# A change to a kernel

A Trainium2 kernel in raw Bass. Each change is traced through the code before it is run; then its result is given, and at the end why.

## The inputs

From the reference program:

~~~python
D_MODEL = 1024
BATCH = 1
SEQ = 256
DEPTH = 2
CHUNK = 64
Q_BLOCK = 128
D_MIX = D_MODEL
N_GROUPS = 4
GROUP_WIDTH = D_MIX // N_GROUPS
HEAD_DIM = 64
GROUP_HEADS = GROUP_WIDTH // HEAD_DIM
MLA_Q_LORA = D_MODEL // 4
MLA_KV_LORA = D_MODEL // 8
MLA_NOPE = HEAD_DIM
MLA_ROPE = HEAD_DIM // 2
MLA_V = HEAD_DIM
ROPE_BASE = 10000.0
DIFF_QK = HEAD_DIM // 2
IDX_HEADS = 8
IDX_DIM = 32
TOPK_MAX = 256
CONV_WIDTH = 3
NUM_BUCKETS = 32
MAX_DISTANCE = 128
N_BIAS_HEADS = 2 * GROUP_HEADS + GROUP_HEADS
NORM_EPS = 1e-6
NEG = -1e30
IN_COLS = sum(w for _, w in IN_SPLITS)
GRID_W = 64
CTX_LEN = 256
WIN_H = 8
WIN_W = 16
HD_A = 64
H_A = D_MODEL // 2 // HD_A
H_B = 4
DV_B = D_MODEL // 2 // H_B
DK_B = DV_B // 2
MLSTM_CHUNK = 64
HD_C = 128
H_C = D_MODEL // HD_C
KV_C = max(H_C // 4, 1)
ROPE_THETA = 10000.0
N_EXPERTS = 16
EXP_PER_GROUP = N_EXPERTS // N_GROUPS
TOP_K = 2
D_FF_EXPERT = D_MODEL // 2
N_EVEN = (DEPTH + 1) // 2
N_ODD = DEPTH // 2
D_MIX_2 = H_A * HD_A + H_B * DV_B
def setup_inputs(seed=0):
    out = dict(first_inputs(seed))
    for name, value in second_inputs(seed + 1).items():
        if name != "x":
            out[name + "_2"] = value
    return out
def setup_inputs(seed=0):
    import zlib
    import numpy as np
    out = dict(_drawn_inputs(seed))
    spreads = {}
    factors = {'mla_qa_g': 4.393,
     'mla_kva_g': 2.927,
     'na_q_norm_g_2': 4.927,
     'na_k_norm_g_2': 8.0,
     'na_rpb_2': 64.0,
     'gqa_q_norm_g_2': 8.0,
     'gqa_k_norm_g_2': 7.853}
    for name, (base, spread) in spreads.items():
        noise = np.random.default_rng([zlib.crc32(name.encode()), seed]).standard_normal(out[name].shape)
        drawn = base * np.exp(spread * noise) if base else spread * noise
        out[name] = __import__('jax').numpy.asarray(drawn.astype(out[name].dtype))
    for name, factor in factors.items():
        out[name] = (out[name] * factor).astype(out[name].dtype)
    return out
~~~

## The kernel

This version passes the check below. Parts that the changes do not touch are left out, as marked.

~~~python
import math
from contextlib import ExitStack
import numpy as np
import concourse.bass as bass
from concourse import mybir
F32 = mybir.dt.float32
ALU = mybir.AluOpType
ACT = mybir.ActivationFunctionType
AX = mybir.AxisListType.X
P = 128
D = 1024
KC = D // P
S = 256
T2 = 2 * S
# ... lines 15 to 17 left out
NEG = -1e30
GONE = -3e38
HEADS = 4
# ... lines 21 to 57 left out
for _n, _w in (("ident", P), ("rot1", P), ("rot2", P), ("halves", P), ("share", 1), ("ones", P), ("late", P), ("early", P),
# ... lines 59 to 79 left out
def constants():
    t = np.zeros((P, CONST_W), np.float32)
    def put(name, a):
        lo, hi = CONST[name]
        t[:a.shape[0], lo:hi] = a
    i = np.arange(P)
    put("ident", np.eye(P))
# ... lines 87 to 108 left out
    put("late", 1e30 * (i[:, None] > i[None, :]))
    put("early", 1e30 * (i[:, None] < i[None, :]))
    diag = np.where((i[:, None] < 64) & (i[None, :] >= 64), NEG, 0.0)
    put("chunk", np.concatenate([diag, np.zeros((P, P)), diag], 1))
# ... lines 113 to 136 left out
def build(nc, dr, const_d, out_d, bias_d, rpb_d, ada_d, xrow_d, yrow_d):
    with ExitStack() as ctx:
        def sb(name, shape):
            return ctx.enter_context(nc.sbuf_tensor(name, shape, F32))
        def sem(name):
            return ctx.enter_context(nc.semaphore(name))
# ... lines 143 to 175 left out
        def phase():
            at = [0]
            def take(*shape):
                n = int(np.prod(shape))
                lo = at[0]
                at[0] += n
                assert at[0] <= ARENA, at[0]
                v = arena[:, lo:lo + n]
                if len(shape) == 2:
                    v = v.rearrange("p (a b) -> p a b", a=shape[0])
                if len(shape) == 3:
                    v = v.rearrange("p (a b c) -> p a b c", a=shape[0], b=shape[1])
                return v
            return take
# ... lines 190 to 193 left out
        def cst(name, rows=P):
            lo, hi = CONST[name]
            return const[0:rows, lo:hi]
        ident = cst("ident")
# ... lines 198 to 207 left out
        widx = t1(NB, 8)
        shifted = t1(12 * S)
        t1 = phase()
        t1(12 * S + 2 * 512 + 768 + 256 + 1024 + 512 + 2048 + 5 * 512 + 256 + 16)
        conv_b, conv_c, conv_h = (t1(2, S) for _ in range(3))
        v_a, v_b, v_c = (t1(NB, S) for _ in range(3))
        relu = t1(2, 512)
        index = t1(3 * P)
        taken = t1(8)
        unsel = t1(3 * P)
        probs_m = t1(2, 3 * P)
        kr_and_ki = t1(2 * KC * P)
        kr_w = kr_and_ki[:, 0:KC * P].rearrange("p (k c) -> p k c", k=KC)
        ki_w = kr_and_ki[:, KC * P:].rearrange("p (k c) -> p k c", k=KC)
        o_sq = t1(2 * S)
        barred = kr_and_ki[:, 0:HEADS * 3 * P].rearrange("p (h k) -> p h k", h=HEADS)
        rel_row = arena[0:12, ARENA - 3 * P:ARENA]
        x_in = arena[:, 8192:8192 + 4096].rearrange("p (s b d) -> p s b d", s=2, b=NB)
        h1 = h_t[:, 0:KC * S].rearrange("p (c t) -> p c t", c=KC)
        y1 = h_t[:, KC * S:2 * KC * S].rearrange("p (c t) -> p c t", c=KC)
        h2 = h_t[:, :].rearrange("p (c t) -> p c t", c=KC)
        t2 = phase()
        nq_t, nk_t = t2(4, T2), t2(4, T2)
        nv = t2(4, 512)
        no_bias = t2(S)
        near = t2(NAH, 6 * GRID)
        head_sq = t2(2, T2)
        mq_t, mk_t = t2(2, T2), t2(2, T2)
        mv = t2(4, 4 * 129)
        near_raw = arena[:, ARENA - NAH * 6 * GRID:ARENA]
        t3 = phase()
        t3(4 * T2)
# ... lines 240 to 245 stand in the diff
        g_abs, g_soft = t3(4, 16), t3(4, 16)
        g_in, g_lf = t3(4, 36), t3(4, 36)
        row_store = sb("row_store", [P, 5, T2])
        i_row, f_row, s_row, c_row, m_row = (row_store[0:36, k, :] for k in range(5))
        ada_in = row_store[0:2 * 6 * KC, 0:DEPTH, :].rearrange("r l (q p) -> r l q p", q=4)
        col = t3(4, 2, 36)
        wgt_of = [t3(4, T2), h_t[:, 0:4 * T2].rearrange("p (j t) -> p j t", j=4)]
        qk_of = [t3(4, T2), h_t[:, 4 * T2:8 * T2].rearrange("p (j t) -> p j t", j=4)]
        den = sb("den", [P, 2, 2])
        t4 = phase()
        gq_t = t4(8, S)
        gk_t = t4(2, T2)
        gv = t4(4, S)
        g_sq = t4(2, T2)
        raw = t4(2, T2)
        rsin = t4(2, T2)
        yo_t = t4(8, S)
        t5 = phase()
        h_tok = t5(4, D)
        y_two = t5(4, D)
        x_rows = t5(D)
        xg_t = t5(KC, P)
        silu_t, act_s = t5(FF), t5(FF)
        act_t = t5(4, P)
        y_rows = t5(D)
        score, sel, pick, work = (t5(4, EXPERTS) for _ in range(4))
        spread = t5(4, EXPERTS)
        row_f = t5(2, 4)
        part = t5(2, 4)
        most = t5(1)
        logit_t = y_two[:, 0, 0:T2]
        count = t5(EXPERTS)
# ... lines 278 to 292 left out
        bank = {f: [ctx.enter_context(nc.psum_tensor(f"ps_{f}{i}", [P, 512], F32)) for i in range(2)] for f in FAM}
        filled = {f: sem(f"{f}_filled") for f in FAM}
        drained = {f: sem(f"{f}_drained") for f in FAM}
# ... lines 296 to 308 left out
        vector_step = sem("vector_step")
        scalar_step = sem("scalar_step")
        x_ready = sem("x_ready")
        sq_ready = sem("sq_ready")
        xn_ready = sem("xn_ready")
        h_ready = sem("h_ready")
        rep_ready = sem("rep_ready")
        lora_sq_ready = sem("lora_sq_ready")
        lora_ready = sem("lora_ready")
        krot_ready = sem("krot_ready")
        qrot_ready = sem("qrot_ready")
        relu_used = sem("relu_used")
        unsel_ready = sem("unsel_ready")
        barred_ready = sem("barred_ready")
        bias1_ready = sem("bias1_ready")
        rel_row_ready = sem("rel_row_ready")
        max_ready = sem("max_ready")
        probs_scaled = sem("probs_scaled")
        y_ready = sem("y_ready")
        ada_used = sem("ada_used")
        o_sq_ready = sem("o_sq_ready")
        lam_ready = sem("lam_ready")
        lam_exped = sem("lam_exped")
        cond_zeroed = sem("cond_zeroed")
        cond_ready = sem("cond_ready")
        ada_stored = [sem(f"ada_stored{i}") for i in range(2)]
        ada_loaded = [sem(f"ada_loaded{l}") for l in range(DEPTH)]
        ada_summed = sem("ada_summed")
        mod_ready = sem("mod_ready")
        near_ready = sem("near_ready")
        head_sq_ready = sem("head_sq_ready")
        head_ready = sem("head_ready")
        gate_abs_ready = sem("gate_abs_ready")
# ... lines 342 to 348 stand in the diff
        zeros_ready = sem("zeros_ready")
        zeroed = sem("zeroed")
        scattered = sem("scattered")
        x_loaded = sem("x_loaded")
        y_stored = sem("y_stored")
        gathered = [sem(f"gathered{t}") for t in range(4)]
        first_ready = sem("first_ready")
        part_ready = sem("part_ready")
        weighted = sem("weighted")
        mixed = sem("mixed")
        of_zeroed, of_weights, of_x, of_pe, of_act, of_dve, of_stored = (
            [sem(f"of_{n}{l}") for l in range(2)]
            for n in ("zeroed", "weights", "x", "pe", "act", "dve", "stored"))
        stream = []
        def k_cols(w, c0, n, k=KC):
            return w.rearrange("(k p) n -> p k n", p=P)[:, :, c0:c0 + n]
        def slot_view(buf, k, n, base=0):
            return ring[:, buf, base:base + k * n].rearrange("p (k n) -> p k n", k=k)
        def add(*parts):
            stream.append(parts)
        def modulation_weights(layer, lo, hi):
            for c in range(lo, hi):
                add(((0, KC, 256), k_cols(dr["ada_w_2"][layer], 256 * c, 256)))
        PROJ1 = [("a_cq", 256), ("a_ckv", 160), ("c_kidx", 40), ("c_qidx", 256), ("b_q", 256), ("b_k", 256),
                 ("b_v", 256), ("a_gate", 256), "uq", "ukv", ("b_gate", 256), ("c_q", 256), ("c_k", 256),
                 ("c_v", 256), "mod", ("c_gate", 256), ("d_b", 256), ("d_c", 256), ("d_h", 256), "mod", ("d_gate", 256)]
        for l in range(DEPTH):
            at = 12 * l
            for item in PROJ1:
                if item == "mod":
                    modulation_weights(0, at, at + 2)
                    at += 2
# ... lines 381 to 421 left out
        mark = {}
        slot_end = {}
        FIRST = EXPERTS * CAP[0]
        STEPS = 2 * HEADS
        BESIDE = range(STEPS - 2, STEPS + 4)
# ... lines 427 to 461 left out
        def _(pe):
            use = {f: 0 for f in FAM}
            slot = [0]
            def claim(f):
                k = use[f]
                use[f] += 1
                if k >= 2:
                    pe.wait_ge(drained[f], k - 1)
                return bank[f][k % 2]
            def weights():
# ... lines 472 to 479 left out
            def chain(out, pairs, ready=None):
                for i, (w, a) in enumerate(pairs):
                    if ready:
                        ready(i)
                    last = pe.matmul(out, w, a, start=(i == 0), stop=(i == len(pairs) - 1))
                return last
            def feature_major(h, n, t0=0, ready=None):
                buf = weights()
# ... lines 488 to 501 left out
            def token_major(h, blocks):
                buf = weights()
# ... lines 504 to 515 left out
            def norm(h, n):
# ... lines 517 to 519 left out
                def pairs(lo, hi):
                    for q in range(lo, hi):
# ... lines 522 to 524 left out
                    if hi == 4:
# ... lines 526 to 528 left out
            def quarter_sum(out, sq, k):
                q = 32 * (k % 4)
                return pe.matmul(out[q:q + 32, :], cst("ones")[:, 0:32], sq, start=(k < 4), stop=(k >= 4))
            def sum_quarters(n):
# ... lines 533 to 535 left out
                pe.matmul(b[:, 0:n], cst("share").to_broadcast([P, P]), root[:, 1, 0:n], start=True, stop=True
# ... lines 537 to 542 left out
            def out_projection(h, n, slot_out):
                for i in range(4):
                    slot_out(slot_view(weights(), KC, 256))
# ... lines 546 to 552 left out
            def x_turned(s):
                for c in range(0, KC, 2):
                    b = claim("turn")
                    for cc in range(2):
                        for t in range(NB):
                            lo = cc * S + t * P
                            last = pe.transpose(b[:, lo:lo + P], x_in[:, s, t, (c + cc) * P:(c + cc + 1) * P], ident)
# ... lines 560 to 563 left out
            pe.transpose(b[:, 0:ROWS_A], rows_a[0:ROWS_A, :], ident[0:ROWS_A, 0:ROWS_A]).then_inc(filled["turn"], 1)
            def later_setup():
                pe.wait_ge(later_loaded, SETUP_B)
                b = claim("proj")
                pe.matmul(b[0:12, 0:3 * P], rel_tab[:, :], cst("bucket", 32), start=True, stop=True
# ... lines 569 to 571 left out
                pe.transpose(b[:, 0:ADA_ROWS], rows_b[0:ADA_ROWS, :], ident[0:ADA_ROWS, 0:ADA_ROWS]).then_inc(filled["turn"], 1)
# ... lines 573 to 575 left out
            def modulation():
                b = claim("proj")
                for half in range(2):
                    w = slot_view(weights(), KC, 256)
# ... lines 580 to 592 left out
            def attention(units, beside=(), extra=None):
# ... lines 594 to 596 left out
                for i in range(n + 2):
                    if i < n:
                        units[i][0]()
                    if 1 <= i <= n:
# ... lines 601 to 604 left out
                        for j in range(nk):
                            last = pe.transpose(b[:, j * P:(j + 1) * P], probs[:, u % 2, j * P:(j + 1) * P], ident)
# ... lines 607 to 624 left out
            for l in range(DEPTH):
                feature_major(h1, S, ready=mixer_input())
                buf = weights()
# ... lines 628 to 634 left out
                buf = weights()
# ... lines 636 to 650 left out
                pe.matmul(b[:, 0:S], cst("rot1"), ckv_kr[:, 1, :], start=True, stop=True).then_inc(filled["outp"], 1)
                pe.wait_ge(lora_sq_ready, l + 1)
                b = claim("proj")
                chain(b[:, 0:S], [(cst("ones"), lora_sq[:, k, :]) for k in range(2)])
                chain(b[:, S:2 * S], [(cst("ones"), lora_sq[:, 2, :])]).then_inc(filled["proj"], 1)
# ... lines 656 to 669 left out
                if l == 0:
                    pe.wait_ge(bias_loaded, 16)
                    for h in range(0, 12, 2):
                        b = claim("proj")
                        chain(b[:, :], [(cst("flip"), shifted[:, h * S:(h + 2) * S])]).then_inc(filled["proj"], 1)
                    mark["bias"] = use["proj"]
# ... lines 676 to 678 left out
                buf = weights()
# ... lines 680 to 689 left out
                buf = weights()
# ... lines 691 to 703 left out
                pe.matmul(b[:, 0:S], cst("rot1"), qr_raw, start=True, stop=True).then_inc(filled["outp"], 1)
# ... lines 705 to 749 left out
                def subln():
                    pe.wait_ge(o_sq_ready, l + 1)
                    b = claim("proj")
                    chain(b[:, :], [(cst("halves"), o_sq)]).then_inc(filled["proj"], 1)
# ... lines 754 to 766 left out
            def modulation_turned(l):
                pe.wait_ge(ada_summed, l + 1)
                b = claim("outp")
                pe.transpose(b[:, 0:12 * KC], ada_in[:, l, 0, :], ident[0:12 * KC, 0:12 * KC]).then_inc(filled["outp"], 1)
# ... lines 771 to 773 left out
            for c in range(0, NAH * 6 * GRID, 512):
                b = claim("outp")
                chain(b[:, :], [(cst("flip"), near_raw[:, c:c + 512])]).then_inc(filled["outp"], 1)
# ... lines 777 to 779 left out
            def head_sums(sel, buf):
# ... lines 781 to 783 left out
                chain(b[:, :], [(cst(sel), buf[:, (head_n[0] - 1) % 2, :])]).then_inc(filled["proj"], 1)
                mark["head", head_n[0]] = use["proj"]
            for c in range(8):
                if c % 2 == 0:
                    w = slot_view(weights(), KC, 256)
# ... lines 789 to 800 left out
            w = slot_view(weights(), KC, 16)
# ... lines 802 to 839 left out
            attention(units, range(1, 3 * NAH, 4))
            feature_major(h2, T2)
            pe.wait_ge(gate_ready, 1)
            for g in (g_in, g_lf):
                b = claim("proj")
                for t in range(4):
                    last = pe.matmul(b[0:36, t * P:(t + 1) * P], g[:, t, :], ident, start=True, stop=True)
                last.then_inc(filled["proj"], 1)
            mark["rows"] = use["proj"]
            token_major(h2, 4)
            token_major(h2, 4)
            feature_major(h2, T2)
            feature_major(h2, T2)
            k_m = use["proj"]
            pe.wait_ge(scan_ready, 1)
            b = claim("proj")
            for t in range(4):
                for q, r in enumerate((c_row, s_row)):
                    lo = (2 * t + q) * 36
                    last = pe.matmul(b[:, lo:lo + 36], r[:, t * P:(t + 1) * P], ident[0:36, 0:36], start=True, stop=True)
            last.then_inc(filled["proj"], 1)
            got("proj", k_m)
            step_done = {}
            def products(h):
                p0 = 64 * (h % 2)
                for j in range(4):
                    q0 = 0 if j < NB else S
                    b = claim("proj")
                    chain(b[:, q0:T2], [(mk_t[p0:p0 + 64, h // 2, j * P:(j + 1) * P], mq_t[p0:p0 + 64, h // 2, q0:T2])]
                          ).then_inc(filled["proj"], 1)
                mark["qk", h] = use["proj"]
            def running_max(i):
# ... lines 872 to 884 stand in the diff
                pe.wait_ge(wgt_masked, i + 1)
                for i0 in (0, 2):
                    b = claim("outp")
                    for t in (i0, i0 + 1):
                        last = chain(b[:, (t - i0) * 129:(t - i0 + 1) * 129],
                                     [(wgt_of[i % 2][:, j, t * P:(t + 1) * P], mv[:, j, h * 129:(h + 1) * 129])
                                      for j in SEEN[d][t]])
                    last.then_inc(filled["outp"], 1)
# ... lines 893 to 903 stand in the diff
                if 0 <= h < HEADS and i % 2 == 0:
                    got("outp", mark["pv", 2 * h + 1])
                    b = claim("turn")
                    for t in range(4):
                        last = pe.transpose(b[:, t * P:(t + 1) * P], hacc[:, t, h * P:(h + 1) * P], ident)
                    last.then_inc(filled["turn"], 1)
                    mark["hturn", h] = use["turn"]
                if h >= 1 and i % 2 == 0:
                    head_sums("ones", head_sq)
                if i in BESIDE:
                    modulation()
            pe.wait_ge(head_ready, 12)
            def slot_out(w):
                for c in range(2):
                    b = claim("outp")
                    chain(b[:, :], [(w[:, k, c * P:(c + 1) * P], nq_t[:, k, :] if k < 4 else ym_t[:, k - 4, :])
                                    for k in range(KC)]).then_inc(filled["outp"], 1)
            mark["x_even"] = use["outp"] + 8
            out_projection(h2, T2, slot_out)
            def experts(l):
                n = T2 if l == 0 else S
                t0 = T2 - n
                h = h_t[:, 0:KC * n].rearrange("p (c t) -> p c t", c=KC)
                ready = mixer_input()
                b = claim("proj")
                for k in range(KC):
                    q = 32 * (k % 4)
                    ready(k)
                    last = pe.matmul(b[q:q + 32, 0:n], router_w[:, k, :], h[:, k, :], start=(k < 4), stop=(k >= 4))
                last.then_inc(filled["proj"], 1)
                k_logit = use["proj"]
                for t in range(n // P):
                    for c in range(0, KC, 4):
                        b = claim("proj")
                        for j in range(4):
                            last = pe.transpose(b[:, j * P:(j + 1) * P], h[:, c + j, t * P:(t + 1) * P], ident)
                        last.then_inc(filled["proj"], 1)
                    if t == 0:
                        got("proj", k_logit)
                        b = claim("proj")
                        for u in range(n // P):
                            last = pe.matmul(b[:, u * EXPERTS:(u + 1) * EXPERTS], logit_t[:, u * P:(u + 1) * P],
                                             cst("quarters"), start=True, stop=True)
# ... lines 947 to 951 left out
                else:
                    for t in range(NB):
                        for c in range(0, KC, 4):
                            b = claim("proj")
                            for j in range(4):
                                last = pe.transpose(b[:, j * P:(j + 1) * P], x_t[:, c + j, S + t * P:S + (t + 1) * P], ident)
                            last.then_inc(filled["proj"], 1)
                    for c in range(0, KC, 4):
                        b = claim("proj")
                        for j in range(4):
                            g = mod[:, l, 5 * KC + c + j, 0:1].to_broadcast([P, P])
                            last = pe.matmul(b[:, j * P:(j + 1) * P], g, ident, start=True, stop=True)
# ... lines 964 to 968 left out
                chain(b[:, 0:ne], [(cst("before"), chosen)])
                chain(b[:, ne:2 * ne], [(cst("ones"), chosen)]).then_inc(filled["score"], 1)
# ... lines 971 to 992 left out
                def rows_turned(e):
                    pe.wait_ge(x_loaded, 16 * (EXPERTS - 1) * l + 16 * e)
                    for q in range(2):
                        b = bank["turn"][(t0 + q) % 2]
                        for j in range(4):
                            turned = (b[:, j * cap:(j + 1) * cap], x_rows[0:cap, (4 * q + j) * P:(4 * q + j + 1) * P],
                                      ident[0:cap, 0:cap])
# ... lines 1000 to 1026 left out
                def act_turned(e):
                    pe.wait_ge(drained["score"], s0 + 1 + 2 * e)
                    b = bank["score"][(s0 + 1) % 2]
                    for j in range(wide // P):
                        last = pe.transpose(b[:, j * P:(j + 1) * P], act_s[:, j * P:(j + 1) * P], ident)
# ... lines 1032 to 1072 left out
                with pe.If(pe.value_load(most_i[0:1, l:l + 1], min_val=0, max_val=n) > CAP[l]):
                    wv = [slot_view((n0 + c) % RING, 4, FF) for c in range(RING)]
                    def tile(i, first=False):
                        pe.wait_ge(of_weights[l], 96 + 96 * i)
                        pe.wait_ge(of_x[l], 16 + 16 * i)
                        for q in range(2):
                            for j in range(4):
                                last = pe.transpose(bank["turn"][q][:, j * P:(j + 1) * P],
                                                    x_rows[:, (4 * q + j) * P:(4 * q + j + 1) * P], ident)
# ... lines 1082 to 1087 left out
                        for j in range(4):
                            last = pe.transpose(bank["score"][1][:, j * P:(j + 1) * P], act_s[:, j * P:(j + 1) * P], ident)
# ... lines 1090 to 1102 left out
                for t in range(n // P if l == 0 else 0):
                    pe.wait_ge(mixed, 4 * l + t + 1)
                    for c in range(0, KC, 4):
                        b = claim("turn")
                        for j in range(4):
                            last = pe.transpose(b[:, j * P:(j + 1) * P], h_tok[:, t, (c + j) * P:(c + j + 1) * P], ident)
# ... lines 1109 to 1121 left out
            for c in range(6):
                if c < 4:
                    feature_major(h2, S, S, ready if c == 0 else None)
                else:
                    if c == 4:
                        w = slot_view(weights(), KC, 256)
# ... lines 1128 to 1136 left out
                chain(b[:, :], [(cst("rot2"), raw[:, c % 2, :])]).then_inc(filled["outp"], 1)
# ... lines 1138 to 1163 left out
        def _(act):
            use = {f: 0 for f in FAM}
            steps = [0]
            def take(f):
                k = use[f]
                use[f] += 1
                act.wait_ge(filled[f], k + 1)
                return bank[f][k % 2]
# ... lines 1172 to 1175 left out
            def evac(out, func=ACT.Copy, n=512, **kw):
                b = take("proj")
# ... lines 1178 to 1186 left out
            def rms_root(n):
                evac(root[:, 1, 0:n], n=n)
                evac(root[:, 0, 0:n], ACT.Sqrt, n, scale=1.0 / D, bias=EPS)
# ... lines 1190 to 1195 left out
            def later_setup():
                b = take("proj")
                act.activation(rel_row, b[0:12, 0:3 * P], ACT.Copy).then_inc(drained["proj"], 1)
                act.wait_ge(lam_ready, 1)
                act.activation(lam_exp[:, :], lam_sum[:, :], ACT.Exp).then_inc(lam_exped, 1)
# ... lines 1201 to 1212 left out
            def softmax(regions, maps=1, sign=1.0):
# ... lines 1214 to 1217 left out
                for m in range(maps):
                    b = take("score")
# ... lines 1220 to 1222 left out
                    for r, (lo, hi) in enumerate(regions):
                        q = 2 * m + r
                        ins = act.activation(dst[:, lo:hi], b[:, lo:hi], ACT.Exp, scale=sign, bias=negmax[:, u % 2, q:q + 1],
# ... lines 1226 to 1236 left out
            for l in range(DEPTH):
# ... lines 1238 to 1245 left out
                b = take("proj")
                act.activation(kidx_t, b[:, 0:S], ACT.Copy)
                act.activation(widx.rearrange("p a b -> p (a b)"), b[:, S:S + 16], ACT.Copy, scale=IDX_SCALE
# ... lines 1249 to 1252 left out
                b = take("proj")
                act.activation(root[:, 0, 0:S], b[:, 0:S], ACT.Sqrt, scale=1.0 / 256, bias=EPS)
                act.activation(root[:, 0, S:2 * S], b[:, S:2 * S], ACT.Sqrt, scale=1.0 / 128, bias=EPS
                               ).then_inc(drained["proj"], 1)
                evac(bq_t, scale=DIFF_SCALE)
                for j in range(8):
# ... lines 1259 to 1261 left out
                    b = take("score")
# ... lines 1263 to 1271 left out
                evac(qn_t, scale=MLA_SCALE)
                evac(qr_raw, n=S, scale=MLA_SCALE)
# ... lines 1274 to 1276 left out
                evac(sq_t, scale=DSA_SCALE)
# ... lines 1278 to 1286 left out
                warm_up(ACT.Exp)
                two = [(0, P), (P, 3 * P)]
                for i in range(3 * HEADS):
# ... lines 1290 to 1296 left out
                    if i == 2 * HEADS - 1:
                        evac(root[:, 0, :], ACT.Sqrt, scale=1.0 / 64, bias=EPS)
# ... lines 1299 to 1302 left out
            def shift(h, l, which, n):
                for i, s in enumerate((1, 0) if n == T2 else (0,)):
                    for c in range(KC):
# ... lines 1306 to 1308 left out
                        ins = act.activation(v, v, ACT.Identity, scale=gain[:, l, which, s, c:c + 1],
                                             bias=mod[:, l, 24 * which + c, s:s + 1])
# ... lines 1311 to 1316 left out
            def head_root(i, width, scale=True):
                if i >= 2:
                    act.wait_ge(head_ready, i - 1)
                evac(root[:, i % 2, :], ACT.Sqrt, scale=1.0 / width if scale else 1.0, bias=EPS if scale else EPS * width)
# ... lines 1321 to 1323 left out
            for c in range(9):
                if c < 8:
                    b = take("proj")
# ... lines 1327 to 1337 left out
            for c in range(2):
                evac(mq_t[:, c, :], scale=64 ** -0.5)
            warm_up(ACT.Exp)
# ... lines 1341 to 1345 left out
            step(act.activation(g_soft, g_abs, ACT.Exp, scale=-1.0))
            act.activation(g_soft, g_soft, ACT.Ln, bias=1.0).then_inc(gate_soft_ready, 1)
            for c in range(2):
                evac(mk_t[:, c, :])
            for r in (i_row, f_row):
                b = take("proj")
                act.activation(r, b[0:36, :], ACT.Copy).then_inc(drained["proj"], 1)
            mv4 = mv.rearrange("p b (h c) -> p b h c", h=HEADS)
            for s in range(2):
                for t in (0, 2):
                    b = take("proj")
                    act.activation(mv4[:, t:t + 2, 2 * s:2 * s + 2, 0:P],
                                   b[:, :].rearrange("p (b h c) -> p b h c", b=2, h=2), ACT.Copy
                                   ).then_inc(drained["proj"], 1)
            for c in range(4):
                evac(mo_t[:, c, :], ACT.Sigmoid)
            b = take("proj")
            bv = b[:, 0:288].rearrange("p (t q r) -> p t q r", t=4, q=2)
            act.activation(col[:, :, 0, :], bv[:, :, 0, :], ACT.Copy)
            act.activation(col[:, :, 1, :], bv[:, :, 1, :], ACT.Exp, scale=-1.0).then_inc(drained["proj"], 1)
            act.wait_ge(drained["proj"], use["proj"])
            def products(h):
                if h >= 2:
                    act.wait_ge(wgt_masked, 2 * h - 2)
                for j in range(4):
                    q0 = 0 if j < NB else S
                    b = take("proj")
                    act.activation(qk_of[h % 2][:, j, q0:T2], b[:, q0:T2], ACT.Copy).then_inc(drained["proj"], 1)
            def weights(i):
                h, d = i // 2, i % 2
                r = 32 * d + h
                wgt = wgt_of[i % 2]
# ... lines 1378 to 1391 stand in the diff
            for i in range(STEPS + 4):
                h = i // 2 - 1
                if h >= 1 and i % 2 == 1:
                    head_root(8 + h - 1, P)
                if i - 1 in BESIDE:
                    modulation_out()
                if i + 1 < STEPS:
                    if (i + 1) % 2 == 0:
                        products((i + 1) // 2)
                    weights(i + 1)
                if 0 <= h < HEADS and i % 2 == 1:
                    act.wait_ge(drained["turn"], mark["hturn", h])
                    head_square(ym_t[:, h, :], head_sq)
            modulation_out()
            def experts(l, wait):
                n = T2 if l == 0 else S
                h = h_t[:, 0:KC * n].rearrange("p (c t) -> p c t", c=KC)
                squares(h, T2 - n, n, wait)
                rms_root(n)
                shift(h, l, 1, n)
                warm_up(ACT.Sigmoid)
                evac(logit_t[:, 0:n], n=n)
                for t in range(n // P):
                    for c in range(0, KC, 4):
                        b = take("proj")
                        act.activation(h_tok[:, t, :].rearrange("p (k a) -> p k a", k=KC)[:, :, 16 * c:16 * c + 64],
                                       b[:, :].rearrange("p (a k) -> p k a", k=KC), ACT.Copy).then_inc(drained["proj"], 1)
                    if t == 0:
                        evac(score[:, 0:n // P, :], ACT.Sigmoid, n // P * EXPERTS)
                if l == 1:
                    for t in range(NB):
                        for c in range(0, D, 512):
                            evac(out_tok[:, t, c:c + 512])
# ... lines 1425 to 1478 left out
                for t in range(n // P):
                    act.wait_ge(gathered[t], 32 * l + 32)
                    act.activation(h_tok[:, t, :], h_tok[:, t, :], ACT.Identity, scale=part[:, 0, t:t + 1]
# ... lines 1482 to 1488 left out
            for c in range(6):
                b = take("proj")
# ... lines 1491 to 1494 left out
                act.activation(raw[:, c % 2, :], b[:, :], ACT.Identity, scale=vec[:, row:row + 1]
# ... lines 1496 to 1499 left out
            warm_up(ACT.Exp)
# ... lines 1501 to 1505 left out
        def _(dve):
            use = {f: 0 for f in FAM}
            steps = [0]
            def take(f):
                k = use[f]
                use[f] += 1
                dve.wait_ge(filled[f], k + 1)
                return bank[f][k % 2]
# ... lines 1514 to 1517 left out
            def turn_copy(out, n=512, rows=P):
                b = take("turn")
# ... lines 1520 to 1528 left out
            def x_turned(s):
                for c in range(0, KC, 2):
                    b = take("turn")
# ... lines 1532 to 1563 left out
            def attention(units, extra=None):
                n = len(units)
                base = unit[0]
                for i in range(n + 2):
                    if 1 <= i <= n:
                        regions, maps, nk, _, scale, _ = units[i - 1]
# ... lines 1570 to 1575 left out
                        if maps == 2:
                            step(dve.tensor_scalar(inv[:, par, 2:4], inv[:, par, 2:4], scale, None, ALU.mult))
                        for r, (lo, hi) in enumerate(regions):
                            ins = dve.tensor_scalar(pr[:, lo:hi], pr[:, lo:hi], inv[:, par, r:r + 1], None, ALU.mult)
                            if maps == 2:
                                step(ins)
                                ins = dve.scalar_tensor_tensor(out=pr[:, lo:hi], in0=probs_m[:, par, lo:hi],
                                                               scalar=inv[:, par, 2 + r:3 + r], in1=pr[:, lo:hi],
                                                               op0=ALU.mult, op1=ALU.add)
                        ins.then_inc(probs_scaled, 1)
                    if i < n:
# ... lines 1587 to 1589 left out
                        for m in range(maps):
                            b = take("score")
                            for r, (lo, hi) in enumerate(regions):
                                q = 2 * m + r
                                most = negmax[:, par, q:q + 1]
                                if callable(lowest):
                                    mask, scale = lowest(m, r)
                                    s = b[:, lo:hi]
                                    if len(mask.shape) == 3:
                                        s = s.rearrange("p (a b) -> p a b", a=2)
                                    ins = dve.tensor_tensor_reduce(out=s, in0=s, in1=mask, scale=scale, scalar=-GONE,
                                                                   op0=ALU.add, op1=ALU.min, accum_out=most)
                                elif lowest:
                                    ins = dve.tensor_reduce(most, b[:, lo:hi], AX, ALU.min)
                                else:
                                    ins = dve.tensor_reduce(most, b[:, lo:hi], AX, ALU.max, negate=True)
# ... lines 1606 to 1611 left out
                    if i >= 2:
                        units[i - 2][3](take("outp")).then_inc(drained["outp"], 1)
                unit[0] += n
            def rotate(dst, src, b, ready):
                step(dve.tensor_tensor(dst, src, cst("cos1"), ALU.mult))
                dve.tensor_tensor(rstd[:, 0:S], b[:, 0:S], cst("sin1"), ALU.mult).then_inc(drained["outp"], 1)
# ... lines 1618 to 1620 left out
            for l in range(DEPTH):
# ... lines 1622 to 1625 left out
                for i, (dst, n, lo) in enumerate(((kr_w, 160, P), (ki_w, 40, 0))):
                    m = first_slot[l * 35 + 1 + i]
                    dve.wait_ge(ring_loaded[m % RING], landed[m])
                    src = slot_view(m % RING, KC, n)[:, :, lo:lo + 32].unsqueeze(2).to_broadcast([P, KC, 4, 32])
# ... lines 1630 to 1632 left out
                b = take("outp")
# ... lines 1634 to 1643 left out
                for t in range(NB):
                    kn = (t + 1) * P
                    lo = 0 if t == 0 else P
                    for g in range(4):
                        idx_n += 1
                        dve.wait_ge(drained["score"], mark["score0", l] + idx_n - 8 * l)
                        for j in range(2):
                            first = g == 0 and j == 0
                            ins = dve.scalar_tensor_tensor(out=index[:, lo:lo + kn],
                                                           in0=relu[:, (idx_n - 1) % 2, j * kn:(j + 1) * kn],
                                                           scalar=widx[:, t, g + 4 * j:g + 4 * j + 1],
                                                           in1=cst("chunk")[:, lo:lo + kn] if first else index[:, lo:lo + kn],
# ... lines 1656 to 1661 left out
                for lo, hi in ((0, P), (P, 3 * P)):
                    for _ in range(TOPK // 8):
                        step(dve.max(taken, index[:, lo:hi]))
                        step(dve.match_replace(index[:, lo:hi], taken, index[:, lo:hi], GONE))
                dve.tensor_scalar(unsel, index, -2e38, NEG, ALU.is_gt, ALU.mult).then_inc(unsel_ready, 1)
                b = take("outp")
                dve.wait_ge(drained["proj"], mark["qr", l])
                rotate(qrot, qr_raw, b, qrot_ready)
                if l == 0:
                    dve.wait_ge(drained["proj"], mark["bias"])
# ... lines 1672 to 1696 left out
                units += [(two, 1, 3, gated(0, h, 0), None, table(cst("chunk"))) for h in range(HEADS)]
# ... lines 1698 to 1713 left out
                for c in range(0, KC, 2):
                    b = take("outp")
# ... lines 1716 to 1730 left out
            def modulation(l):
                b = take("outp")
                bias = ada_b[:, l * 6 * KC:(l + 1) * 6 * KC].unsqueeze(1).to_broadcast([P, 2, 6 * KC])
                dve.tensor_tensor(mod[:, l, :, :].rearrange("p j s -> p s j"),
                                  b[:, 0:12 * KC].rearrange("p (s j) -> p s j", s=2), bias, ALU.add
# ... lines 1736 to 1758 left out
            outside = cst("outside").unsqueeze(1).to_broadcast([P, 8, GRID])
            for c in range(0, NAH * 6, 8):
                b = take("outp")
# ... lines 1762 to 1772 left out
            b = take("outp")
            dve.tensor_tensor(g_raw, b[:, 0:64].rearrange("p (t g) -> p t g", t=4),
                              gate_b[:, :].unsqueeze(1).to_broadcast([P, 4, 16]), ALU.add).then_inc(drained["outp"], 1)
# ... lines 1776 to 1810 left out
            step(dve.tensor_tensor(c_row, i_row, s_row, ALU.subtract))
            step(dve.tensor_tensor_scan(m_row[fw, :], c_row[fw, :], c_row[fw, :], NEG, ALU.max, ALU.max))
            step(dve.tensor_tensor_scan(m_row[bw, 0:S][:, ::-1], c_row[bw, 0:S][:, ::-1], c_row[bw, 0:S][:, ::-1], NEG,
                                        ALU.max, ALU.max))
            step(dve.tensor_tensor_scan(m_row[bw, S:T2][:, ::-1], c_row[bw, S:T2][:, ::-1], c_row[bw, S:T2][:, ::-1],
                                        m_row[bw, 0:1], ALU.max, ALU.max))
            dve.tensor_tensor(s_row, s_row, m_row, ALU.add).then_inc(scan_ready, 1)
            def weights(i):
                h, d = i // 2, i % 2
                dve.wait_ge(drained["score"], mark["weights", i])
                if d == 0:
                    dve.wait_ge(drained["proj"], mark["qk", h])
                for j, lo, hi in [(j, j, j + 1) for j in range(4)] + RANGES[d]:
                    v = wgt_of[i % 2][:, j, lo * P:hi * P]
                    ins = dve.tensor_tensor(v, v, qk_of[h % 2][:, j, lo * P:hi * P], ALU.mult)
                ins.then_inc(wgt_masked, 1)
            def outputs(i):
                h, d = i // 2, i % 2
                r = 32 * d + h
                for i0 in (0, 2):
                    b = take("outp")
                    nd = den[:, 0, :]
                    step(dve.tensor_copy(nd, b[:, P:P + 130:129]))
                    step(dve.scalar_tensor_tensor(out=nd, in0=nd, scalar=-1.0, in1=nd, op0=ALU.mult, op1=ALU.max))
                    step(dve.tensor_tensor(nd, nd, col[:, i0:i0 + 2, 1, r], ALU.max))
                    step(dve.reciprocal(den[:, 1, :], nd))
                    for t in (i0, i0 + 1):
                        num = b[:, (t - i0) * 129:(t - i0) * 129 + P]
                        dst = hacc[:, t, h * P:(h + 1) * P]
                        if d == 0:
                            ins = dve.tensor_scalar(dst, num, den[:, 1, t - i0:t - i0 + 1], None, ALU.mult)
                        else:
                            ins = dve.scalar_tensor_tensor(out=dst, in0=num, scalar=den[:, 1, t - i0:t - i0 + 1],
# ... lines 1844 to 1854 stand in the diff
                if 0 <= h < HEADS and i % 2 == 0:
                    turn_copy(ym_t[:, h, :])
                if h >= 1 and i % 2 == 1:
                    h -= 1
                    head_rstd(8 + h)
                    step(dve.scalar_tensor_tensor(out=ym_t[:, h, :], in0=ym_t[:, h, :], scalar=col_of("ml_g", h),
                                                  in1=rstd[:, :], op0=ALU.mult, op1=ALU.mult))
                    dve.tensor_tensor(ym_t[:, h, :], ym_t[:, h, :], mo_t[:, h, :], ALU.mult).then_inc(head_ready, 1)
            def add_gated(b, c, l, j, streams):
                for i, s in streams:
                    t = slice(T2 - S, T2) if s == 0 else slice(0, S)
                    ins = dve.scalar_tensor_tensor(out=x_t[:, c, t], in0=b[:, i * S:(i + 1) * S],
                                                   scalar=mod[:, l, j + c, s:s + 1], in1=x_t[:, c, t],
                                                   op0=ALU.mult, op1=ALU.add)
                return ins
            BOTH = [(0, 1), (1, 0)]
            for c in range(KC):
                add_gated(take("outp"), c, 0, 2 * KC, BOTH).then_inc(drained["outp"], 1)
            def experts(l):
                n = T2 if l == 0 else S
                nb = n // P
                h = h_t[:, 0:KC * n].rearrange("p (c t) -> p c t", c=KC)
                normalise(h, n)
                if l == 0:
                    modulation_sum(1)
                dve.wait_ge(drained["proj"], mark["router", l])
                sc, se, pk, wk = (t[:, 0:nb, :] for t in (score, sel, pick, work))
                g4 = lambda t: t.rearrange("p b (g e) -> p (b g) e", g=4)
                step(dve.tensor_tensor(se, sc, router_b[:, :].unsqueeze(1).to_broadcast([P, nb, EXPERTS]), ALU.add))
                ps = pair[:, 0:4 * nb, :]
                sg = g4(se)
                dve.tensor_tensor(ps[:, :, 0:3], sg[:, :, 0:3], sg[:, :, 1:4], ALU.add)
                dve.tensor_tensor(ps[:, :, 3:5], sg[:, :, 0:2], sg[:, :, 2:4], ALU.add)
# ... lines 1888 to 1891 left out
                rank = cst("rank")
                def first_largest(src, out, w):
                    bc = lambda t: t.unsqueeze(2).to_broadcast([P, nb, w])
                    rk = rank[:, EXPERTS - w:EXPERTS].unsqueeze(1).to_broadcast([P, nb, w])
# ... lines 1896 to 1901 left out
                gb = gp.rearrange("p b g -> p (b g)").unsqueeze(2).to_broadcast([P, 4 * nb, 4])
# ... lines 1903 to 1912 left out
                b = take("score")
# ... lines 1914 to 1923 left out
                for t in range(nb):
                    ins = dve.tensor_scalar(pick_first[:, t, :], cst("slot"), first_place[:, t:t + 1], None, ALU.is_equal)
                ins.then_inc(first_ready, 1)
                tmp = scratch[:, 0:nb, :]
                step(dve.tensor_tensor(sp, wk, cst(f"base{l}").unsqueeze(1).to_broadcast([P, nb, EXPERTS]), ALU.add))
                for s in range(MORE[l] // EXPERTS):
                    if s == 0:
                        step(dve.scalar_tensor_tensor(out=tmp, in0=wk, scalar=float(CAP[l]),
                                                      in1=cst(f"over{l}").unsqueeze(1).to_broadcast([P, nb, EXPERTS]),
# ... lines 1933 to 1947 left out
                dve.tensor_tensor(part[:, :, 0:nb], part[:, :, 0:nb], tq.unsqueeze(1).to_broadcast([P, 2, nb]), ALU.mult
# ... lines 1949 to 1961 left out
                    dve.tensor_tensor(act_s[:, 0:wide], silu_t[:, 0:wide], bank["score"][s0 % 2][:, 0:wide], ALU.mult
                                      ).then_inc(drained["score"], 1)
                def product_turned(e):
                    dve.wait_ge(filled["score"], s0 + 2 + 2 * e)
                    dve.tensor_copy(act_t.rearrange("p c t -> p (c t)")[:, 0:wide], bank["score"][(s0 + 1) % 2][:, 0:wide]
                                    ).then_inc(drained["score"], 1)
# ... lines 1968 to 1991 left out
                        dve.tensor_tensor(act_s, silu_t, bank["score"][0][:, :], ALU.mult).then_inc(of_dve[l], 1)
                        dve.wait_ge(of_pe[l], 3 + 4 * i)
                        dve.tensor_copy(act_t.rearrange("p c t -> p (c t)"), bank["score"][1][:, :]
                                        ).then_inc(of_dve[l], 1)
# ... lines 1996 to 2000 left out
                if l == 0:
                    for t in range(nb + 1):
                        if t < nb:
                            mix(t).then_inc(mixed, 1)
                        if t >= 1:
                            lo = (t - 1) * P
                            s = 1 if lo < S else 0
                            for c in range(0, KC, 4):
                                b = take("turn")
# ... lines 2010 to 2021 left out
            cos2 = cst("cos2").unsqueeze(1).to_broadcast([P, 2, S])
            sin2 = cst("sin2").unsqueeze(1).to_broadcast([P, 2, S])
            for c in range(6):
                dve.wait_ge(drained["proj"], mark["raw", c])
                b = take("outp")
# ... lines 2027 to 2034 left out
                else:
                    lat = slice(S, T2)
                    dve.tensor_tensor(rs[:, lat], b[:, lat], cst("sin2"), ALU.mult).then_inc(drained["outp"], 1)
                    dve.wait_ge(drained["outp"], use["outp"])
                    step(dve.tensor_tensor(r[:, lat], r[:, lat], cst("cos2"), ALU.mult))
# ... lines 2040 to 2049 left out
            for c in range(0, KC, 2):
                b = take("outp")
# ... lines 2052 to 2058 left out
        def _(pool):
# ... lines 2060 to 2064 left out
            def modulation_rows(lo, hi):
                for k in range(lo, hi):
# ... lines 2067 to 2104 left out
            pool.dma_start(first, zeros[0:CAP[0], :].unsqueeze(1).to_broadcast([CAP[0], EXPERTS, D])).then_inc(zeroed, 16)
# ... lines 2106 to 2212 left out
def kernel(**inputs):
# ... lines 2214 to 2222 left out
    bias = nc.dram_tensor("bias_rows", (12, 3 * P), F32, kind="Internal").ap()
    rpb = nc.dram_tensor("rpb_rows", (2 * NAH * 6, 2 * GRID), F32, kind="Internal").ap()
    ada = nc.dram_tensor("modulation_parts", (DEPTH, 2, 4, 6 * D), F32, kind="Internal").ap()
    rows = [nc.dram_tensor(n, (EXPERTS * CAP[0] + max(MORE) * P, D), F32, kind="Internal").ap() for n in ("expert_in", "expert_out")]
    build(nc, {n: aps[f"in_{n}"] for n in INPUTS}, aps["const_table"], out, bias, rpb, ada, *rows)
    r = run(nc, [arrays], core_ids=[0])
    return r.results[0]["out_0"]
~~~

## The check

Each version is built for the chip and then run in the instruction-level simulator with its race detector on. The run must end, and the outputs must be finite and agree with the reference within bounds. A version can fail by a data race, a semaphore race, a deadlock, NaN or inf, wrong values, a read of memory that it has not written, or a refusal by the build. The simulator fills memory that was never written with NaN and refuses most reads of bytes that still belong to an earlier tile.

## Change 1, to the kernel above

~~~diff
--- before.py
+++ after.py
@@ -240,6 +240,7 @@
         ym_t = t3(4, T2)
         mo_t = t3(4, T2)
         hacc = t3(4, 512)
+        diag = t3(2, T2)
         t3 = phase()
         t3(4 * T2 * 3 + S + NAH * 6 * GRID + 2 * T2 + 4 * T2 + 4 * 4 * 129)
         g_raw = t3(4, 16)
@@ -342,7 +343,7 @@
         gate_soft_ready = sem("gate_soft_ready")
         gate_ready = sem("gate_ready")
         scan_ready = sem("scan_ready")
-        wgt_ready = sem("wgt_ready")
+        diag_ready = sem("diag_ready")
         wgt_masked = sem("wgt_masked")
         chosen_ready = sem("chosen_ready")
         row_ready = sem("row_ready")
@@ -872,13 +873,8 @@
                 h, d = i // 2, i % 2
                 r = 32 * d + h
                 pick_row = ident[0:36, r:r + 1].to_broadcast([36, P])
-                tri = cst("early" if d else "late").unsqueeze(1).to_broadcast([P, 4, P])
                 b = claim("score")
                 chain(b[:, :], [(pick_row, m_row)]).then_inc(filled["score"], 1)
-                b = claim("score")
-                chain(b[:, :].rearrange("p (a b) -> p a b", a=4),
-                      [(pick_row, m_row.rearrange("p (a b) -> p a b", a=4)), (ident, tri)]
-                      ).then_inc(filled["score"], 1)
                 mark["weights", i] = use["score"]
             def weighted_values(i):
                 h, d = i // 2, i % 2
@@ -893,11 +889,12 @@
                 mark["pv", i] = use["outp"]
             products(0)
             running_max(0)
+            running_max(1)
             for i in range(STEPS + 4):
-                if i + 1 < STEPS:
-                    if (i + 1) % 2 == 0:
-                        products((i + 1) // 2)
-                    running_max(i + 1)
+                if i + 1 < STEPS and (i + 1) % 2 == 0:
+                    products((i + 1) // 2)
+                if i + 2 < STEPS:
+                    running_max(i + 2)
                 if i < STEPS:
                     weighted_values(i)
                 h = i // 2 - 1
@@ -1378,14 +1375,13 @@
                 if i >= 2:
                     act.wait_ge(filled["outp"], mark["pv", i - 2])
                 b = take("score")
+                act.wait_ge(diag_ready, i + 1)
                 for j, lo, hi in RANGES[d]:
-                    ins = act.activation(wgt[:, j, lo * P:hi * P], b[:, lo * P:hi * P], ACT.Exp, scale=-1.0,
-                                         bias=col[:, j, 0, r:r + 1])
-                ins.then_inc(drained["score"], 1)
-                b = take("score")
+                    act.activation(wgt[:, j, lo * P:hi * P], b[:, lo * P:hi * P], ACT.Exp, scale=-1.0,
+                                   bias=col[:, j, 0, r:r + 1])
                 for j in range(4):
-                    ins = act.activation(wgt[:, j, j * P:(j + 1) * P], b[:, j * P:(j + 1) * P], ACT.Exp, scale=-1.0,
-                                         bias=col[:, j, 0, r:r + 1])
+                    ins = act.activation(wgt[:, j, j * P:(j + 1) * P], diag[:, i % 2, j * P:(j + 1) * P], ACT.Exp,
+                                         scale=-1.0, bias=col[:, j, 0, r:r + 1])
                 ins.then_inc(drained["score"], 1)
             products(0)
             weights(0)
@@ -1844,11 +1840,20 @@
                                                            in1=dst, op0=ALU.mult, op1=ALU.add)
                     ins.then_inc(drained["outp"], 1)
                     dve.wait_ge(drained["outp"], use["outp"])
-            use["score"] += 2 * STEPS
+            def diagonal(i):
+                if i >= 2:
+                    dve.wait_ge(drained["score"], mark["weights", i - 2])
+                tri = cst("early" if i % 2 else "late").unsqueeze(1).to_broadcast([P, 4, P])
+                four = lambda t: t.rearrange("p (a b) -> p a b", a=4)
+                dve.tensor_tensor(four(diag[:, i % 2, :]), four(take("score")[:, :]), tri, ALU.add).then_inc(diag_ready, 1)
+            diagonal(0)
+            diagonal(1)
             weights(0)
             for i in range(STEPS + 4):
                 if i + 1 < STEPS:
                     weights(i + 1)
+                if i + 2 < STEPS:
+                    diagonal(i + 2)
                 if i < STEPS:
                     outputs(i)
                 h = i // 2 - 1
~~~

### Trace

1. Hunks in order.
 - Arena: `diag = t3(2, T2)` is added after `hacc`, 1024 floats per partition.
 - Semaphores: `wgt_ready` goes, `diag_ready` comes.
 - PE `running_max`: the second `score` claim (row plus triangle through `ident`) goes, leaving one claim per step.
 - PE schedule: `running_max(1)` moves to the prologue and the loop issues `running_max(i + 2)`.
 - ACT `weights`: one take, a wait on `diag_ready`, range exps from the bank, diagonal exps from `diag`, one drain.
 - DVE: `use["score"] += 2 * STEPS` goes. `diagonal(i)` takes the bank and writes `diag[:, i % 2]`; calls are 0 and 1 up front, then i+2.

2. Where does `diag` lie? The first `t3` skips 4*512 = 2048. Then `ym_t` is 2048..4096, `mo_t` 4096..6144, `hacc` 6144..8192 and `diag` 8192..9216. In `t2`, `nq_t`, `nk_t` and `nv` end at 6144 and `no_bias` at 6400. `near` has NAH*6*GRID floats, 3072 with 8 heads and grid 64, so it ends at 9472. `head_sq` follows at 9472, then `mq_t`, `mk_t` and `mv` up to 14608. The second `t3` skip adds up to the same 14608, so gates, `col` and the weight buffers taken from `t3` lie above. `diag` covers only `near`, with 256 floats to spare below `head_sq`. No arena maximum grows, so there is no space question.

3. Is `near` still in use when `diagonal(0)` writes? Its bias is consumed by the neighbourhood attention on DVE (`tensor_tensor_reduce` with a mask). That attention ends before the scan on the same engine, with many waits between. `hacc` already covers another part of `near` on that basis. The early `x_in` at 8192 is older still.

4. Who takes 8192..9216 next? `x_rows` in `t5` starts at 4096 + 4096 = 8192. Its DMA is in lines left out. Printed lines show expert rows starting from `h_tok`, which ACT fills after its whole `STEPS` loop. Rows scattered from those bytes must precede a load of them, so ACT's last `diag` read is behind. `yo_t` (7168..9216) is later again.

5. Counts of `score`. Let k0 be the use before the phase. PE claims 8 times, ACT takes once in each of `weights(0..7)`, and DVE takes once in each of `diagonal(0..7)`: 0 and 1, then i+2 for i = 0..5. All three end at k0+8. ACT increments `drained["score"]` 8 times. The old total was 16, so parity for the later bank choices by `s0 % 2` is unchanged. The DVE counter was at k0 here, since the removed line only skipped ahead by this phase's takes.

6. Marks: `mark["weights", i]` is set after one claim, so it is k0+i+1. DVE `weights(i)` waits `drained["score"] >= k0+i+1`, which ACT posts on its last diagonal exp of step i. ACT's queue is strict FIFO, so the earlier range exps of that step are done too. The PE block is traced before DVE, so all eight marks exist.

7. Can DVE and ACT read one bank at once? The Trainium skill's PSUM page says that ScalarE and VectorE reads of one bank and quadrant collide as well. `diagonal(i)` reads bank (k0+i)%2. ACT has `act.wait_ge(diag_ready, i + 1)` before both loops, range exps included. `diag_ready` is on the `tensor_tensor` itself, so ACT starts after DVE's read completes. Other banks may be touched in parallel.

8. Can PE overwrite the bank too early? `running_max(2)` claims k0+2 and waits `drained >= k0+1`, posted by ACT `weights(0)`, which itself followed `diag_ready >= 1`. Hence both readers are finished. `running_max(1)` in the prologue waits `drained >= k0`, met by the earlier phases. The last, `running_max(7)` at i = 5, waits k0+6, ACT `weights(5)`.

9. Can `diagonal(i)` overwrite a slot still read? `diagonal(2)` writes slot 0 after `dve.wait_ge(drained["score"], mark["weights", 0])`, k0+1, posted by the last read of slot 0. `diagonal(7)` waits k0+6, the reads of `weights(5)` from slot 1. Covered.

10. Deadlock, start. PE: `products(0)`, maxima 0 and 1, then `running_max(2)` needs ACT `weights(0)`. DVE `diagonal(0)` needs only filled k0+1, `diagonal(1)` k0+2. ACT `products(0)` and `weights(0)` then run. PE goes on to `weighted_values(0)`, needing `wgt_masked` 1 from DVE `weights(0)`. No circle.

11. Middle trip, i = 3. PE: `products(2)`, whose bank drains need ACT `products(2)` in ACT trip 3, gated by `wgt_masked >= 2` and by ACT trip 2's end. Then `running_max(5)` needs ACT `weights(3)`, in ACT trip 2. That needs `pv` 1 (PE trip 1) and `diag_ready` 4, DVE trip 1. DVE trip 1 needs ACT `weights(2)`, ACT trip 1, and filled k0+4, PE trip 1. DVE trip 0 ends with `outputs(0)`, needing PE trip 0. Every edge points backwards.

12. Does head work close a new cycle? ACT `weights(i)` now depends on DVE having finished trip i-3. For i = 7 this is trip 4: `outputs(4)` and `turn_copy` for h = 1. PE trip 4 transposes after `running_max(6)`, which needs ACT `weights(4)` from ACT trip 3. `got("outp", ...)` needs DVE `outputs(3)`. For i = 6, DVE trip 3 has no head normalisation, since h = 0. DVE trip 5 (`head_rstd(8)`) precedes no remaining `diagonal`: the last is in trip 5 ahead of it. `modulation_out` starts at ACT trip 7, after `weights(7)`.

13. Order within `proj` and `outp`: PE keeps products, values, head sums, modulation; ACT keeps its matching order. Only `score` moved.

14. Values. The old second bank held m plus 1e30 where `late` or `early` is nonzero, since `ident` times the triangle is the triangle. DVE now adds the same constant to the same broadcast m. `i % 2` equals d, so the direction matches. The exp with scale -1 and bias `col` sees the same argument, giving zero in masked places.

15. Legality. `tensor_tensor` has one PSUM input and one SBUF input, within the limit of one PSUM tensor input, and writes SBUF in fp32. The views are [128, 4, 128] on all three, with a step-0 broadcast as input. The remaining chain has one matmul, so `start` and `stop` are both set. `diag` in `constants()` is a local of another function. `wgt_ready` appears in no printed use.

16. No fault was found. The riskiest new access is the shared DVE/ACT read of one score bank, closed by `act.wait_ge(diag_ready, i + 1)` standing ahead of both read loops; the reuse of `diag` is closed by the wait on `mark["weights", i - 2]`. The forecast is that the version will pass. What remains uncertain is left-out lines using the old name or the `near` bytes.

Verdict before the run: it passes the check (chance of passing: 91 in 100).

### Result

The version passed the check. It also gave the right result on a Trainium2 chip.

## Why change 1 passed

A near version failed with a data race:

~~~text
PsumBankConflict: PSUM bank conflict (core 0): Activation READ(ps_score0) and the earlier DVE READ(ps_score0) both use PSUM bank 2, partitions 0-31, and nothing orders them: the earlier instruction is DVE instruction #698 and engine Activation is only synchronized with DVE instructions through #697.
Prior Instruction I-7220 : DVE TensorTensor wait:S[score_filled]>=73 out=[dt.float32@arena_set+8192:[[20400, 128], [1, 512]]] in=[dt.float32@ps_score0_set:[[512, 128], [1, 512]], dt.float32@const_set+641:[[3233, 128], [0, 4], [1, 128]]] op=AluOpType.add  update:S[diag_ready]++1
[cut]
~~~

From that version to this one:

~~~diff
--- before.py
+++ after.py
@@ -1376,8 +1376,8 @@
                     act.wait_ge(filled["outp"], mark["pv", i - 2])
                 b = take("score")
+                act.wait_ge(diag_ready, i + 1)
                 for j, lo, hi in RANGES[d]:
                     act.activation(wgt[:, j, lo * P:hi * P], b[:, lo * P:hi * P], ACT.Exp, scale=-1.0,
                                    bias=col[:, j, 0, r:r + 1])
-                act.wait_ge(diag_ready, i + 1)
                 for j in range(4):
                     ins = act.activation(wgt[:, j, j * P:(j + 1) * P], diag[:, i % 2, j * P:(j + 1) * P], ACT.Exp,
~~~

The weak spot is one `score` bank with two readers on different engines. Before the change only ACT read these banks in this phase. Now `diagonal(i)` on DVE reads bank (k0+i)%2 and ACT's range exps read it too. Both follow the same PE fill, which orders neither against the other. The rule comes from the Trainium skill's PSUM page: ScalarE and VectorE reads of one bank and quadrant collide, even reads against reads.

`act.wait_ge(diag_ready, i + 1)` stands ahead of the `RANGES[d]` loop. Since `diag_ready` is incremented by the DVE `tensor_tensor` itself, ACT touches the bank only once that read is complete.

The near version had this line between the two loops. There it protected the `diag` bytes but left the range exps free. The message names exactly that: an ACT read of `ps_score0` against the DVE TensorTensor I-7220, with ACT synchronized only through DVE #697, one short of #698. I-7220 writes `arena_set+8192`, slot 0 of `diag`, and updates `diag_ready`. Which even step it was is not printed.

PE refills a bank only after ACT's drain, which follows `diag_ready`, so that drain covers both readers. `dve.wait_ge(drained["score"], mark["weights", i - 2])` guards reuse of `diag`. The passing version was right on the chip; the near version on a chip is not run, though the page says such colliding reads mostly return wrong data.

The trace in hindsight. The forecast was right. Step 7 decided it: it asked whether DVE and ACT could read one bank at once and closed this with the wait ahead of both loops, the line whose position the near run tests. Steps 8 and 9 recount correctly: `running_max(7)` and `diagonal(7)` both wait for k0+6. Steps 3 and 4 rested partly on left-out lines about `near` and the expert row loads, and step 2 took 8 heads and grid 64 for `NAH` and `GRID`, whose kernel lines are not printed; the reference's `H_A` and `GRID_W` have these values. The message confirms `diag` at offset 8192, and the passed check, race detector and agreement of the outputs together, settles the overlap doubts for that run.

To carry over. When a second engine starts reading a PSUM bank that another engine already reads, check that one engine's wait on the other stands before its first access to the bank, not merely before its use of the other's result.
